# A change to a kernel

A Trainium2 kernel in Tile for eight cores. Each change is traced through the code before it is run; then its result is given, and at the end why.

## The inputs

From the reference program:

~~~python
D_MODEL = 1024
BATCH = 1
SEQ = 512
DEPTH = 2
CHUNK = 64
EPS = 1e-6
ROPE_THETA = 10000.0
A_WIDTH = 512
A_GROUPS = 4
A_GROUP_DIM = A_WIDTH // A_GROUPS
A_BLOCK = 128
B_HEADS = 4
B_HEAD_DIM = 128
B_WIDTH = B_HEADS * B_HEAD_DIM
IDX_HEADS = 8
IDX_DIM = 64
TOPK_MAX = 256
Q_BLOCK = 128
SPLIT_SIZES = (A_WIDTH, A_WIDTH, A_WIDTH,
               B_WIDTH, B_WIDTH, B_WIDTH, B_WIDTH,
               IDX_HEADS * IDX_DIM, IDX_DIM, IDX_HEADS,
               D_MODEL, D_MODEL)
IN_WIDTH = sum(SPLIT_SIZES)
kernel_name = "hybrid_gmlp_dsa_gated_trunk"
_drawn_inputs = setup_float32
def setup_float32(seed: int = 0) -> dict:
    key = jax.random.key(0)
    ks = jax.random.split(key, 16)
    f32 = jnp.float32
    nrm = lambda k, shape, scale: jax.random.normal(k, shape, f32) * scale
    return {
        "x": jax.random.normal(ks[0], (BATCH, SEQ, D_MODEL), f32),
        "norm_g": 1.0 + nrm(ks[1], (DEPTH, D_MODEL), 0.02),
        "w_in": nrm(ks[2], (DEPTH, D_MODEL, IN_WIDTH), D_MODEL ** -0.5),
        "gate_b": nrm(ks[3], (DEPTH, 2, D_MODEL), 0.02),
        "a_ln_g": 1.0 + nrm(ks[4], (DEPTH, A_WIDTH), 0.02),
        "a_ln_b": nrm(ks[5], (DEPTH, A_WIDTH), 0.02),
        "a_ws": nrm(ks[6], (DEPTH, A_GROUPS, A_BLOCK, A_BLOCK), A_BLOCK ** -0.5),
        "a_bs": 1.0 + nrm(ks[7], (DEPTH, A_GROUPS, A_BLOCK), 0.02),
        "q_norm_g": 1.0 + nrm(ks[8], (DEPTH, B_HEAD_DIM), 0.02),
        "k_norm_g": 1.0 + nrm(ks[9], (DEPTH, B_HEAD_DIM), 0.02),
        "w_oa": nrm(ks[10], (DEPTH, A_WIDTH, D_MODEL), A_WIDTH ** -0.5),
        "w_ob": nrm(ks[11], (DEPTH, B_WIDTH, D_MODEL), B_WIDTH ** -0.5),
        "w_out": nrm(ks[12], (DEPTH, D_MODEL, D_MODEL), D_MODEL ** -0.5),
    }
def setup_float32(seed=0):
    import zlib
    import numpy as np
    out = dict(_drawn_inputs(seed))
    spreads = {}
    factors = {'norm_g': 3.473,
     'gate_b': 8.0,
     'a_ln_g': 8.0,
     'a_ln_b': 8.0,
     'a_bs': 8.0,
     'q_norm_g': 8.0,
     'k_norm_g': 8.0}
    for name, (base, spread) in spreads.items():
        noise = np.random.default_rng([zlib.crc32(name.encode()), seed]).standard_normal(out[name].shape)
        drawn = base * np.exp(spread * noise) if base else spread * noise
        out[name] = __import__('jax').numpy.asarray(drawn.astype(out[name].dtype))
    for name, factor in factors.items():
        out[name] = (out[name] * factor).astype(out[name].dtype)
    return out
def setup_inputs():
    return {k: jnp.asarray(v).astype(jnp.bfloat16) for k, v in setup_float32(0).items()}
~~~

## The kernel

This version passes the check below.

~~~python
import numpy as np
import ml_dtypes
import concourse.bass as bass
from concourse import mybir
from concourse.kernels.custom_comms.operand import get_peer_info
from concourse.libnrt import ArmIdentity
AF = mybir.ActivationFunctionType
ALU = mybir.AluOpType
AX = mybir.AxisListType
BF = mybir.dt.bfloat16
F16 = mybir.dt.float16
F32 = mybir.dt.float32
EPS = 1e-6
NEG = -1.0e30
NEGT = -1.0e29
GONE = -3.0e38
GROUPS = [list(range(8))]
C_U, C_V, C_Z, C_BQ, C_BK, C_BV, C_BZ, C_IQ, C_GA, C_GB = (
    0, 512, 1024, 1536, 2048, 2560, 3072, 3584, 4168, 5192)
def input_shard_spec():
    return {"x": (None, ("core_a", "core_b", "hbm"), None)}
def _tables():
    pos = np.arange(512, dtype=np.float32)
    def rope(dim):
        inv = (10000.0 ** (-np.arange(0, dim, 2, dtype=np.float32) / dim)).astype(np.float32)
        ang = pos[:, None] * inv[None, :]
        return np.cos(ang).astype(np.float32), np.sin(ang).astype(np.float32)
    ci, si = rope(64)
    cq, sq = rope(128)
    core = np.zeros((8, 128, 136), np.float32)
    p = np.arange(128)
    f = p % 32
    sgn = np.where((p % 64) < 32, -1.0, 1.0).astype(np.float32)
    chunk = (p[:, None] // 64) * 4 + np.arange(4)[None, :]
    for c in range(8):
        rows = slice(64 * c, 64 * c + 64)
        core[c, :, 0:64] = ci[rows, :][:, f].T
        core[c, :, 64:128] = si[rows, :][:, f].T * sgn[:, None]
        core[c, :, 128] = np.where((c % 2 == 0) & (p >= 64), 0.0, 1.0)
        core[c, c // 4, 130] = 1.0
        core[c, :, 131:135] = np.where(chunk > c, NEG, 0.0)
    rq = np.zeros((128, 2, 4, 64), np.float32)
    for n in range(4):
        rq[:, 0, n, :] = cq[128 * n:128 * n + 128]
        rq[:, 1, n, :] = sq[128 * n:128 * n + 128]
    return core, rq.reshape(128, 512).astype(np.float16)
class InOrder:
    def __init__(self, tc, eng):
        self.tc, self.eng, self.last = tc, eng, None
    def chain(self, ins):
        if self.last is not None:
            after(self.tc, ins, self.last, mybir.DependencyClass.NoSync)
        self.last = ins
    def __getattr__(self, name):
        fn = getattr(self.eng, name)
        def call(*args, **kw):
            i = fn(*args, **kw)
            self.chain(i.ins)
            return i
        return call
def after(tc, later, earlier, kind=mybir.DependencyClass.Sync):
    reason = mybir.DependencyReason.DATA if kind == mybir.DependencyClass.Sync else mybir.DependencyReason.SCHED_ONLY
    tc.add_manual_dep(later, earlier.name, mybir.DependencyInfo(kind, reason))
def kernel(tc, ins, outs):
    nc = tc.nc
    out = outs[0]
    core_np, rq_np = _tables()
    core_t = nc.inline_tensor(core_np, "t_core")
    rq_t = nc.inline_tensor(rq_np, "t_rq")
    pid = nc.sync.partition_id()
    pida = nc.scalar.partition_id()
    V, A, G, T, S = (InOrder(tc, e) for e in (nc.vector, nc.scalar, nc.gpsimd, nc.tensor, nc.sync))
    with tc.sbuf_pool(name="sb", bufs=1) as sb, tc.sbuf_pool(name="wk", bufs=1) as wk, tc.psum_pool(name="ps", bufs=8) as ps:
        def bank(shape, dt=F32, tag="t"):
            return ps.tile(shape, dt, name="bk_" + tag, tag=tag, bufs={"c": 4, "t": 3, "s": 1}[tag])
        def st(shape, dt, name):
            return sb.tile(shape, dt, name=name)
        def bc(ap, shape):
            return ap.to_broadcast(shape)
        G_ = [None]
        def load(t, src):
            i = S.dma_start(out=t, in_=src)
            if G_[0] is not None:
                after(tc, i.ins, G_[0])
        xn = st([64, 1024], BF, "xn")
        load(xn[:], ins["x"][0])
        vec = st([16, 128], BF, "vec")
        sel = st([128, 2, 2, 64], BF, "sel")
        perm = st([128, 2, 2, 32], BF, "perm")
        qkr = [st([2, 128], BF, f"qkr{l}") for l in range(2)]
        eyeb = st([128, 128], BF, "eyeb")
        eye16 = st([128, 128], F16, "eye16")
        onesb = st([128, 128], BF, "onesb")
        gbr = st([4, 128], BF, "gbr")
        core = st([128, 136], F32, "core")
        adm = st([128, 4], BF, "adm")
        rq = st([128, 2, 4, 64], F16, "rq")
        W = [{}, {}]
        def weights(l):
            d, w = W[l], ins["w_in"][l]
            rows = "(a p) n -> p a n"
            def tile(key, shape, name=None):
                if key not in d:
                    d[key] = wk.tile(shape, BF, name=name or key)
                return d[key]
            def cols(key, col, n, name=None, o=0, tot=None, ks=slice(0, 8)):
                t = tile(key, [128, 8, tot or n], name)
                load(t[:, ks, o:o + n], w[128 * ks.start:128 * ks.stop, col].rearrange(rows, p=128))
            for h in range(2):
                yield lambda h=h: cols("idx", slice(C_IQ, C_IQ + 584), 584, ks=slice(4 * h, 4 * h + 4))
                if l == 0 and h == 0:
                    yield lambda: load(vec[0:16, :], ins["norm_g"][:, :].rearrange("l (k p) -> (l k) p", p=128))
            def small0():
                load(core[:], core_t[bass.ds(pid, 1)].rearrange("o p f -> p (o f)"))
                for l in range(2):
                    load(qkr[l][0:1, :], ins["q_norm_g"][l:l + 1, :])
                    load(qkr[l][1:2, :], ins["k_norm_g"][l:l + 1, :])
                    load(gbr[2 * l:2 * l + 2, :], ins["gate_b"][l].rearrange("a n -> (a n)")[bass.ds(pid * 256, 256)].rearrange("(j p) -> j p", p=128))
            if l == 0:
                yield small0
            cv = bass.ds(pid * 128 + (pid // 4) * (C_BV - C_V - 512) + C_V, 128)
            def small():
                load(rq[:], rq_t[:, :].rearrange("p (a n d) -> p a n d", a=2, n=4))
            yield lambda: cols("vq", bass.ds(pid * 128 + C_BQ, 128), 128, o=128, tot=256)
            if l == 0:
                yield small
            def small2():
                t = tile("ws", [64, 4, 128])
                load(t[:], ins["a_ws"][l, :, bass.ds((pid % 2) * 64, 64), :].rearrange("g i j -> i g j"))
                t = tile("row", [1, 1280])
                load(t[:, 768:1280], ins["a_ln_g"][l:l + 1, :])
                load(t[:, 0:512], ins["a_ln_b"][l:l + 1, :])
                load(t[:, 512:768].rearrange("o (g i) -> o g i", g=4), ins["a_bs"][l:l + 1, :, bass.ds((pid % 2) * 64, 64)])
            yield lambda: cols("vq", cv, 128, tot=256)
            yield lambda: cols("uz", bass.ds(pid * 256 + (pid + 6) // 8 * 512 + pid // 4 * 1536, 256), 256)
            yield small2
            yield lambda: cols("g", bass.ds(pid * 256 + C_GA, 256), 256)
            def ow(key, a, b, n):
                t = tile(key, [128, n, 1024], f"{key}{l}")
                load(t[:, a:b, :], ins[key][l, 128 * a:128 * b, :].rearrange(rows, p=128))
            for h in range(2):
                yield lambda h=h: ow("w_oa", 2 * h, 2 * h + 2, 4)
            for h in range(2):
                yield lambda h=h: ow("w_out", 2 * h, 2 * h + 2, 8)
            for h in range(2):
                yield lambda h=h: ow("w_ob", 2 * h, 2 * h + 2, 4)
            for h in range(2, 4):
                yield lambda h=h: ow("w_out", 2 * h, 2 * h + 2, 8)
        todo = [*weights(0), *weights(1)]
        def pump(n, gate):
            G_[0] = gate.ins if isinstance(gate, bass.BassInstruction) else gate
            for _ in range(n):
                if todo:
                    todo.pop(0)()
        pump(6, None)
        V.memset(onesb[:], 1.0)
        G.affine_select(out=eyeb[:], in_=onesb[:], pattern=[[-1, 128]], compare_op=ALU.is_equal, fill=0.0, base=0, channel_multiplier=1)
        G.tensor_copy(out=eye16[:], in_=eyeb[:])
        ones2 = st([128, 256], BF, "ones2")
        V.memset(ones2[:], 1.0)
        G.affine_select(out=sel[:], in_=ones2[:].rearrange("p (a h j) -> p a h j", a=2, h=2), pattern=[[-64, 2], [0, 2], [-1, 64]], compare_op=ALU.is_equal, fill=0.0, base=0, channel_multiplier=1)
        G.affine_select(out=perm[:], in_=ones2[:, 0:128].rearrange("p (a h j) -> p a h j", a=2, h=2), pattern=[[-64, 2], [32, 2], [-1, 32]], compare_op=ALU.is_equal, fill=0.0, base=-32, channel_multiplier=1)
        selb = sel[:].rearrange("p a h j -> p (a h j)")
        permb = perm[:].rearrange("p a h j -> p (a h j)")
        eyeb, eye16, onesb = eyeb[:], eye16[:], onesb[:]
        ones32 = st([64, 128], F32, "ones32")
        V.memset(ones32[:], 1.0)
        ones16 = st([64, 128], BF, "ones16")
        V.memset(ones16[:], 1.0)
        mhalf = st([128, 4], F32, "mhalf")
        V.memset(mhalf[:], -0.5)
        warm = st([128, 512], BF, "warm")
        V.memset(warm[:], 1.0)
        def heat(dst, n, gate=None):
            for i in range(n):
                m = T.matmul(dst, lhsT=warm[:, 0:128], rhs=warm[:, 0:dst.shape[-1]], start=True, stop=True, skip_group_check=True)
                if gate is not None and i == 0:
                    after(tc, m.ins, gate.ins)
        hb = bank([128, 512], tag="s")
        heat(hb[:], 5)
        xT = st([128, 8, 64], F32, "xT")
        x1 = st([128, 8, 64], F32, "x1T")
        pv = bank([128, 20], BF)
        vecT = st([128, 16], F32, "vecT")
        gbh = st([128, 4], F32, "gbh")
        yA = [st([128, 8, 256], BF, f"yA{q}") for q in range(2)]
        for l in range(2):
            d = W[l]
            def wt(shape, dt, name):
                return wk.tile(shape, dt, name=name)
            kiT = wt([128, 8, 64], F16, "kiT")
            hA = wt([128, 8, 512], F16, "hA")
            vA = wt([128, 8, 512], F16, "vA")
            qA = wt([128, 8, 512], F16, "qA")
            g1 = wt([128, 8, 128], F16, "g1")
            g2 = wt([128, 8, 128], F16, "g2")
            shared = [kiT[:], hA[:], vA[:], qA[:], g1[:], g2[:]] + ([yA[0][:], yA[1][:]] if l else [])
            with tc.collective(replica_groups=GROUPS, shared_outs=shared, sems=len(shared)) as cc:
                def send(i, dst, src, pat):
                    n0 = len(nc.cur_bb.bb.instructions)
                    inc = cc.remote_dma_broadcast_einops(dst[:], src, remote_sem=cc.sems[i], **pat)
                    trig = [t for t in nc.cur_bb.bb.instructions[n0:] if "Trigger" in type(t).__name__][-1]
                    G.chain(trig)
                    cc.wait_inc(cc.sems[i], inc, acquire=[dst[:]])
                    return trig
                GATHER = dict(repeat="R p f -> S p R f")
                hT = wt([128, 8, 64], F16, "hT")
                if l == 0:
                    hi = hT
                    ss = wt([64, 2], F32, "ss")
                    sqj = wt([64, 1024], BF, "sqj")
                    A.activation(out=sqj[:, 0:512], in_=xn[:, 0:512], func=AF.Square, accum_out=ss[:, 0:1])
                    V.scalar_tensor_tensor(out=sqj[:, 512:1024], in0=xn[:, 512:1024], scalar=1.0, in1=xn[:, 512:1024], op0=ALU.mult, op1=ALU.mult, accum_out=ss[:, 1:2])
                    ms = wt([64, 1], F32, "ms")
                    V.tensor_scalar(out=ms[:], in0=ss[:, 1:2], scalar1=1.0 / 1024, scalar2=EPS, op0=ALU.mult, op1=ALU.add)
                    V.scalar_tensor_tensor(out=ms[:], in0=ss[:, 0:1], scalar=1.0 / 1024, in1=ms[:], op0=ALU.mult, op1=ALU.add)
                    rstd = wt([64, 1], F32, "rstd")
                    G.tensor_tensor(out=rstd[:], in0=ms[:], in1=mhalf[0:64, 0:1], op=ALU.pow)
                    heat(hb[:], 5)
                    dg = [wt([64, 64], BF, f"dg{q}") for q in range(2)]
                    V.tensor_scalar(out=dg[0][:], in0=eyeb[0:64, 0:64], scalar1=rstd[:], scalar2=None, op0=ALU.mult)
                    V.scalar_tensor_tensor(out=dg[1][:], in0=eyeb[0:64, 0:64], scalar=rstd[:], in1=dg[0][:], op0=ALU.mult, op1=ALU.subtract)
                    ph = bank([128, 8, 64], tag="c")
                    for k in range(8):
                        for q in range(2):
                            T.matmul(ph[:, k, :], lhsT=xn[:, k * 128:k * 128 + 128], rhs=dg[q][:], start=(q == 0), stop=(q == 1))
                    T.transpose(pv[:, 0:16], vec[0:16, :], eyeb[0:16, 0:16])
                    A.copy(vecT[:, 0:16], pv[:, 0:16])
                    for hf in range(2):
                        o = slice(4 * hf, 4 * hf + 4)
                        V.tensor_tensor(out=hT[:, o, :], in0=ph[:, o, :], in1=bc(vecT[:, o].unsqueeze(2), [128, 4, 64]), op=ALU.mult)
                    T.transpose(pv[:, 16:20], gbr[:], eyeb[0:4, 0:4])
                    V.tensor_scalar(out=gbh[:], in0=pv[:, 16:20], scalar1=0.5, scalar2=None, op0=ALU.mult)
                    V.tensor_copy(adm[:], core[:, 131:135])
                    pr1 = bank([128, 64])
                    for q in range(2):
                        T.matmul(pr1[:], lhsT=ones16[:], rhs=dg[q][:], start=(q == 0), stop=(q == 1))
                    r1b = wt([128, 64], F32, "r1b")
                    A.copy(r1b[:], pr1[:])
                    c12 = wt([64, 2], F32, "c12")
                    gr = wt([128, 8, 64], F32, "gr")
                else:
                    hi = wt([128, 8, 64], F16, "hi")
                    sq = wt([128, 8, 64], BF, "sq")
                    xg = wt([128, 8, 64], F32, "xg")
                    hb = bank([128, 512], tag="s")
                    for hf in range(2):
                        o = slice(4 * hf, 4 * hf + 4)
                        A.activation(out=sq[:, o, :], in_=xT[:, o, :], func=AF.Square)
                        V.tensor_tensor(out=hi[:, o, :], in0=xT[:, o, :], in1=gr[:, o, :], op=ALU.mult)
                        G.tensor_tensor(out=xg[:, o, :], in0=xT[:, o, :], in1=gr[:, o, :], op=ALU.mult)
                    heat(hb[:], 2)
                    pss = bank([64, 1])
                    for k in range(8):
                        T.matmul(pss[:], lhsT=sq[:, k, :], rhs=onesb[:, 0:1], start=(k == 0), stop=(k == 7))
                    ms = wt([64, 1], F32, "ms")
                    rstd = wt([64, 1], F32, "rstd")
                    dg = wt([64, 64], F32, "dg")
                    prs = bank([128, 64])
                wi = d["idx"]
                pk = bank([128, 64], tag="c")
                pi = [bank([128, 136 - 8 * q], tag="c") for q in range(2)]
                def proj(h, *bb):
                    for b in bb:
                        for k in range(4 * h, 4 * h + 4):
                            if b == 0:
                                for s in range(2):
                                    T.matmul(pk[64 * s:64 * s + 64, :], lhsT=wi[:, k, 512:576], rhs=hi[:, k, :], start=(k == 0), stop=(k == 7), skip_group_check=True)
                            elif b < 5:
                                T.matmul(pi[b // 3][:, (b - 1) % 2 * 64:(b - 1) % 2 * 64 + 64], lhsT=wi[:, k, 128 * b - 128:128 * b], rhs=hi[:, k, :], start=(k == 0 and b % 2 == 1), stop=(k == 7), skip_group_check=True)
                            else:
                                for s in range(2):
                                    T.matmul(pi[0][64 * s:64 * s + 64, 128:136], lhsT=hi[:, k, :], rhs=wi[:, k, 576:584], start=False, stop=(k == 7), skip_group_check=True)
                xi = wt([128, 320], F16, "xi")
                t1 = wt([128, 5, 64], F32, "t1")
                t2 = wt([128, 5, 64], F32, "t2")
                qk16 = wt([128, 5, 64], F16, "qk16")
                pkr = bank([128, 64])
                proj(0, 0)
                if l:
                    heat(hb[:], 2)
                else:
                    proj(0, 1, 5, 2, 3, 4)
                proj(1, 0)
                if l:
                    V.tensor_scalar(out=ms[:], in0=pss[:], scalar1=c12[:, 0:1], scalar2=c12[:, 1:2], op0=ALU.mult, op1=ALU.add)
                    G.tensor_tensor(out=rstd[:], in0=ms[:], in1=mhalf[0:64, 0:1], op=ALU.pow)
                    V.tensor_scalar(out=dg[:], in0=eyeb[0:64, 0:64], scalar1=rstd[:], scalar2=None, op0=ALU.mult)
                gs = wt([128, 128], F32, "gs")
                gt = wt([128, 128], F32, "gt")
                qk2 = wt([2, 128], BF, "qk2")
                V.tensor_scalar(out=qk2[:], in0=qkr[l][:], scalar1=core[0:2, 130:131], scalar2=None, op0=ALU.mult)
                A.copy(xi[:, 256:320], pk[:])
                V.tensor_tensor(out=t1[:, 4, :], in0=pk[:], in1=core[:, 0:64], op=ALU.mult)
                if l:
                    proj(0, 1)
                proj(1, 1)
                T.matmul(pkr[:], lhsT=permb, rhs=xi[:, 256:320], start=True, stop=True)
                pgs = bank([128, 128])
                T.matmul(pgs[:], lhsT=onesb[0:2, :], rhs=qk2[:], start=True, stop=True)
                V.tensor_tensor(out=t2[:, 4, :], in0=pkr[:], in1=core[:, 64:128], op=ALU.mult)
                if l:
                    T.matmul(prs[:], lhsT=ones32[:], rhs=dg[:], start=True, stop=True)
                    V.tensor_tensor(out=t1[:, 4, :], in0=t1[:, 4, :], in1=t2[:, 4, :], op=ALU.add)
                    iki = V.tensor_tensor(out=qk16[:, 4, :], in0=t1[:, 4, :], in1=prs[:], op=ALU.mult)
                else:
                    iki = ild = V.tensor_tensor(out=qk16[:, 4, :], in0=t1[:, 4, :], in1=t2[:, 4, :], op=ALU.add)
                for b in (5, 2):
                    if l:
                        proj(0, b)
                    proj(1, b)
                qs = [slice(0, 2), slice(2, 4)]
                def rope(q, t, src, o):
                    V.tensor_tensor(out=t[:, qs[q], :], in0=src[:, 0:128].rearrange("p (b i) -> p b i", b=2), in1=bc(core[:, o:o + 64].unsqueeze(1), [128, 2, 64]), op=ALU.mult)
                A.copy(xi[:, 0:128], pi[0][:, 0:128])
                rope(0, t1, pi[0], 0)
                iw = wt([128, 8], F32, "iw")
                A.copy(iw[:], pi[0][:, 128:136])
                for b in (3, 4):
                    if l:
                        proj(0, b)
                    proj(1, b)
                A.copy(xi[:, 128:256], pi[1][:])
                if l:
                    for hf in range(2):
                        o = slice(4 * hf, 4 * hf + 4)
                        ild = V.tensor_tensor(out=hT[:, o, :], in0=xg[:, o, :], in1=bc(prs[:].unsqueeze(1), [128, 4, 64]), op=ALU.mult)
                send(0, kiT, qk16[:, 4, :], GATHER)
                pump(5 if l == 0 else 6, ild)
                send(1, hA, hT[:].rearrange("p k i -> p (k i)"), GATHER)
                for q in range(2):
                    pir = bank([128, 128], tag="c")
                    heat(hb[:], 2 - q)
                    T.matmul(pir[:], lhsT=permb, rhs=xi[:, 128 * q:128 * q + 128], start=True, stop=True)
                    rope(q, t2, pir, 64)
                    V.tensor_tensor(out=qk16[:, qs[q], :], in0=t1[:, qs[q], :], in1=t2[:, qs[q], :], op=ALU.add)
                    if q == 0:
                        rope(1, t1, pi[1], 0)
                hA4 = hA[:].rearrange("p r (k i) -> p r k i", k=8)
                wd = wt([128, 8, 128], F16, "wd")
                for h in range(8):
                    if h % 2:
                        V.tensor_scalar(out=wd[:, h, :], in0=eye16, scalar1=iw[:, h:h + 1], scalar2=None, op0=ALU.mult)
                    else:
                        A.activation(out=wd[:, h, :], in_=eye16, func=AF.Copy, scale=iw[:, h:h + 1])
                pq = bank([128, 4, 128])
                pvv = bank([128, 4, 128])
                def vqproj(dst, o, rs):
                    for r in rs:
                        p0 = 64 * (r % 2)
                        for k in range(8):
                            T.matmul(dst[p0:p0 + 64, r // 2, :], lhsT=hA4[:, r, k, :], rhs=d["vq"][:, k, o:o + 128], start=(k == 0), stop=(k == 7))
                order = [(0, 2), (1, 3), (4, 6), (5, 7)]
                rl = wt([128, 8, 256], F16, "rl")
                pS2 = bank([128, 512], tag="s")
                pS = pS2[:, 0:256]
                heat(pS2[:], 2)
                T.matmul(pS[:], lhsT=eyeb, rhs=bc(adm[:].unsqueeze(2), [128, 4, 64]), start=True, stop=False)
                for bi, hs in enumerate(order):
                    psc = bank([128, 2, 256], tag="c")
                    s = hs[0] % 2
                    for j, h in enumerate(hs):
                        for kh in range(2):
                            T.matmul(psc[64 * kh:64 * kh + 64, j, :], lhsT=qk16[64 * s:64 * s + 64, h // 2, :],
                                     rhs=kiT[64 * s:64 * s + 64, 4 * kh:4 * kh + 4, :], start=True, stop=True)
                    if bi % 2 == 0:
                        irl = A.activation(out=rl[:, 2 * bi:2 * bi + 2, :], in_=psc[:], func=AF.Relu)
                    else:
                        irl = V.tensor_scalar(out=rl[:, 2 * bi:2 * bi + 2, :], in0=psc[:], scalar1=0.0, scalar2=None, op0=ALU.max)
                for bi in range(4):
                    for j in range(2):
                        T.matmul(pS[:], lhsT=wd[:, order[bi][j], :], rhs=rl[:, 2 * bi + j, :], start=False, stop=(bi == 3 and j == 1))
                m8 = wt([128, 128], F32, "m8")
                sw = wt([128, 128], F32, "sw")
                cur = wt([128, 256], F32, "cur")
                def rounds():
                    for r in range(16):
                        src = pS if r == 0 else cur
                        im = V.max(out=m8[:, 8 * r:8 * r + 8], in_=src[:])
                        if r < 15:
                            V.match_replace(out=cur[:], in_to_replace=m8[:, 8 * r:8 * r + 8], in_values=src[:], imm_value=GONE)
                        yield im
                top = rounds()
                def topk(n):
                    for _ in range(n):
                        im = next(top)
                    return im
                junk1 = wt([128, 1], F32, "junk1")
                A.activation(out=junk1[:], in_=mhalf[:, 0:1], func=AF.Gelu_apprx_tanh)
                A.copy(gs[:], pgs[:])
                A.activation(out=gt[:, 0:64], in_=pgs[:, 64:128], func=AF.Copy, scale=-1.0)
                rg = wt([128, 2, 4, 2, 64], F32, "rg")
                G.tensor_tensor(out=rg[:, 0], in0=bc(rq[:, 0].unsqueeze(2), [128, 4, 2, 64]), in1=bc(gs[:].rearrange("p (t d) -> p t d", t=2).unsqueeze(1), [128, 4, 2, 64]), op=ALU.mult)
                for t, src in enumerate((gt, gs)):
                    G.tensor_tensor(out=rg[:, 1, :, t, :], in0=rq[:, 1], in1=bc(src[:, 0:64].unsqueeze(1), [128, 4, 64]), op=ALU.mult)
                vqproj(pq, 128, range(8))
                vqproj(pvv, 0, range(8))
                xq = wt([128, 4, 2, 64], F32, "xq")
                A.copy(xq[:].rearrange("p n t d -> p n (t d)"), pq[:])
                ss4 = wt([128, 4], F32, "ss4")
                junk = wt([128, 128], F32, "junk")
                for n in range(4):
                    A.activation(out=junk[:], in_=pq[:, n, :], func=AF.Square, accum_out=ss4[:, n:n + 1])
                u1 = wt([128, 4, 2, 64], F16, "u1")
                u2 = wt([128, 4, 2, 64], F16, "u2")
                rs4 = wt([128, 4], F32, "rs4")
                G.tensor_tensor(out=u1[:], in0=xq[:], in1=rg[:, 0], op=ALU.mult)
                G.tensor_scalar(out=ss4[:], in0=ss4[:], scalar1=1.0 / 128, scalar2=EPS, op0=ALU.mult, op1=ALU.add)
                G.tensor_tensor(out=rs4[:], in0=ss4[:], in1=mhalf[:], op=ALU.pow)
                vme = wt([128, 4, 128], F16, "vme")
                ivm = A.copy(vme[:], pvv[:])
                send(2, vA, vme[:].rearrange("p n c -> p (n c)"), GATHER)
                for t in range(2):
                    G.tensor_tensor(out=u2[:, :, t, :], in0=xq[:, :, 1 - t, :], in1=rg[:, 1, :, t, :], op=ALU.mult)
                dq = wt([128, 4, 128], F16, "dq")
                for n in range(4):
                    A.activation(out=dq[:, n, :], in_=eye16, func=AF.Copy, scale=rs4[:, n:n + 1])
                gu = [wt([128, 8, 2, 64], F16, f"gu{q}") for q in range(2)]
                def gate(a):
                    pg = bank([128, 8, 64], tag="c")
                    for k in range(8):
                        lt = d[("g", "uz")[a // 2]][:, k, a % 2 * 128:a % 2 * 128 + 128]
                        T.matmul(pg[:], lhsT=lt, rhs=hA4[:, :, k, :], start=(k == 0), stop=(k == 7))
                    if a < 2:
                        return A.activation(out=gu[1][:, :, a, :], in_=pg[:], func=AF.Tanh, bias=gbh[:, 2 * l + a:2 * l + a + 1], scale=0.5)
                    return A.copy(gu[0][:, :, a - 2, :], pg[:])
                if l == 0:
                    pb = bank([128, 8, 64], BF, tag="c")
                    for k in range(8):
                        T.transpose(pb[:, k, :], xn[:, k * 128:k * 128 + 128], eyeb[0:64, 0:64])
                    A.copy(xT[:], pb[:])
                pw = bank([128, 4, 64], BF)
                for g in range(4):
                    T.transpose(pw[:, g, :], d["ws"][:, g, :], eyeb[0:64, 0:64])
                wT = wt([128, 4, 64], BF, "wT")
                A.activation(out=wT[:], in_=pw[:], func=AF.Copy, scale=core[:, 128:129])
                gate(2)
                ptq = bank([128, 4, 128])
                for n in range(4):
                    for u in (u1, u2):
                        T.matmul(ptq[:, n, :], lhsT=u[:, n].rearrange("p t d -> p (t d)"), rhs=dq[:, n, :], start=(u is u1), stop=(u is u2))
                qT = wt([128, 512], F16, "qT")
                iqt = A.copy(qT[:], ptq[:].rearrange("p n d -> p (n d)"))
                pump(1, iqt)
                send(3, qA, qT[:], GATHER)
                plg = bank([128, 512])
                T.matmul(plg[:], lhsT=onesb[0:1, :], rhs=d["row"][:, 768:1280], start=True, stop=True)
                lng = wt([128, 4, 128], BF, "lng")
                A.copy(lng[:].rearrange("p g c -> p (g c)"), plg[:])
                psr = bank([1, 256])
                T.matmul(psr[:], lhsT=onesb[:, 0:1], rhs=wT[:].rearrange("p g i -> p (g i)"), start=True, stop=True)
                srow = wt([1, 256], F16, "srow")
                A.copy(srow[:], psr[:])
                vA4 = vA[:].rearrange("p r (n c) -> p r n c", n=4)
                gv = [g[:].rearrange("p r (a i) -> p (r a) i", a=2) for g in (g1, g2)]
                vg = wt([128, 512], F32, "vg")
                s1 = wt([128, 4], F32, "s1")
                vsq = wt([128, 512], BF, "vsq")
                vn = wt([128, 512], F16, "vn")
                A.activation(out=vg[:].rearrange("p (r c) -> p r c", r=4), in_=vA4[:, 0:4, bass.ds(pida // 2, 1), :].rearrange("p r o c -> p r (o c)"), func=AF.Gelu_apprx_tanh, accum_out=s1[:, 0:1])
                G.tensor_scalar(out=s1[:, 0:1], in0=s1[:, 0:1], scalar1=-1.0 / 512, scalar2=None, op0=ALU.mult)
                A.activation(out=vsq[:], in_=vg[:], func=AF.Square, bias=s1[:, 0:1], accum_out=s1[:, 1:2])
                G.tensor_scalar(out=s1[:, 1:2], in0=s1[:, 1:2], scalar1=1.0 / 512, scalar2=EPS, op0=ALU.mult, op1=ALU.add)
                G.tensor_tensor(out=s1[:, 2:3], in0=s1[:, 1:2], in1=mhalf[:, 0:1], op=ALU.pow)
                G.tensor_tensor(out=s1[:, 3:4], in0=s1[:, 0:1], in1=s1[:, 2:3], op=ALU.mult)
                ig = gate(3)
                pump(1 if l == 0 else 2, ig)
                send(4, g1, gu[0][:].rearrange("p s a i -> p s (a i)"), dict(rearrange="R p S f -> S p R f"))
                topk(8)
                for o in range(2):
                    A.copy(sw[64 * o:64 * o + 64, 0:64], m8[64 - 64 * o:128 - 64 * o, 0:64])
                A.activation(out=vn[:], in_=vg[:], func=AF.Identity, scale=s1[:, 2:3], bias=s1[:, 3:4])
                qo = wt([128, 4, 64], F16, "qo")
                A.copy(qo[:], qA[:, 0:4, bass.ds(pida * 64, 64)])
                pm = bank([128, 4, 64])
                T.matmul(pm[:], lhsT=onesb[0:1, :], rhs=d["row"][:, 512:768], start=True, stop=False, skip_group_check=True)
                for g in range(4):
                    T.matmul(pm[:, g, :], lhsT=d["row"][:, 128 * g:128 * g + 128], rhs=srow[:, 64 * g:64 * g + 64], start=False, stop=False, skip_group_check=True)
                gate(0)
                vn2 = wt([128, 4, 128], F16, "vn2")
                G.tensor_tensor(out=vn2[:], in0=vn[:].rearrange("p (g c) -> p g c", g=4), in1=lng[:], op=ALU.mult)
                ug = wt([128, 4, 64], F16, "ug")
                zt = wt([128, 4, 64], F16, "zt")
                usz = wt([128, 4, 64], F16, "usz")
                zs = wt([128, 4, 64], F32, "zs")
                zu = wt([128, 4, 64], F32, "zu")
                A.activation(out=ug[:], in_=gv[0][:, 0:4, :], func=AF.Gelu_apprx_tanh)
                A.activation(out=zt[:], in_=gv[0][:, 4:8, :], func=AF.Tanh, scale=0.5)
                igt = gate(1)
                A.activation(out=zs[:], in_=gv[0][:, 8:12, :], func=AF.Tanh, scale=0.5)
                G.tensor_tensor(out=usz[:], in0=ug[:], in1=gv[0][:, 4:8, :], op=ALU.mult)
                pump(5 if l == 0 else 2, igt)
                send(5, g2, gu[1][:].rearrange("p s a i -> p s (a i)"), dict(rearrange="R p S f -> S p R f"))
                G.tensor_tensor(out=zu[:], in0=zs[:], in1=gv[0][:, 8:12, :], op=ALU.mult)
                G.tensor_tensor(out=zs[:], in0=zu[:], in1=gv[0][:, 8:12, :], op=ALU.add)
                if l == 0:
                    G.tensor_tensor(out=gr[:], in0=bc(vecT[:, 8:16].unsqueeze(2), [128, 8, 64]), in1=bc(r1b[:].unsqueeze(1), [128, 8, 64]), op=ALU.mult)
                    G.tensor_tensor(out=c12[:, 1:2], in0=rstd[:], in1=rstd[:], op=ALU.mult)
                    G.tensor_scalar(out=c12[:, 0:1], in0=c12[:, 1:2], scalar1=1.0 / 1024, scalar2=None, op0=ALU.mult)
                    G.tensor_scalar(out=c12[:, 1:2], in0=c12[:, 1:2], scalar1=EPS, scalar2=None, op0=ALU.mult)
                    for q in range(2):
                        G.memset(yA[q][:], 0.0)
                px = [bank([128, 4, 64], tag="c") for _ in range(2)]
                L = [bank([128, 512], tag="c") for _ in range(2)]
                for hp in range(2):
                    for j in range(2):
                        T.matmul(L[hp][64 * j:64 * j + 64, :], lhsT=qo[:, 2 * hp + j, :], rhs=qA[:, 4 + 2 * hp + j, :], start=True, stop=False, skip_group_check=True)
                for g in range(4):
                    T.matmul(pm[:, g, :], lhsT=vn2[:, g, :], rhs=wT[:, g, :], start=False, stop=True, skip_group_check=True)
                heat(px[0][:].rearrange("p b i -> p (b i)"), 2)
                topk(6)
                im = topk(1)
                mix = wt([128, 4, 64], F16, "mix")
                im = topk(1)
                for o in range(2):
                    V.tensor_copy(sw[64 * o:64 * o + 64, 64:128], m8[64 - 64 * o:128 - 64 * o, 64:128])
                mm = wt([128, 128], F32, "mm")
                V.scalar_tensor_tensor(out=mm[:], in0=m8[:], scalar=NEGT, in1=sw[:, ::-1], op0=ALU.max, op1=ALU.max)
                thr = wt([128, 1], F32, "thr")
                V.tensor_reduce(out=thr[:], in_=mm[:], axis=AX.X, op=ALU.min)
                mb = wt([128, 256], BF, "mb")
                imb = V.tensor_scalar(out=mb[:], in0=pS[:], scalar1=thr[:], scalar2=NEG, op0=ALU.is_lt, op1=ALU.mult)
                pump(4, imb)
                sc = 128 ** -0.5
                P = wt([128, 2, 512], F16, "P")
                mx = wt([128, 2], F32, "mx")
                nb = wt([128, 2], F32, "nb")
                zz = wt([128, 2], F32, "zz")
                rz = wt([128, 2], F32, "rz")
                ya = wt([128, 4, 64], F16, "ya")
                poa = bank([128, 8, 64])
                m1 = wt([128, 8, 64], F16, "m1")
                def outp(m, last, kk, bb=range(8)):
                    for b in bb:
                        for k in kk:
                            T.matmul(px[b // 4][:, b % 4, :], lhsT=d["w_out"][:, k, 128 * b:128 * b + 128], rhs=m[:, k, :], start=(not last and b % 4 == 0 and k == 0), stop=(last and k == 7), skip_group_check=True)
                for hp in range(2):
                    for kh in range(2):
                        T.matmul(L[hp][:, 256 * kh:256 * kh + 256], lhsT=selb[:, 128 * kh:128 * kh + 128], rhs=mb[:], start=False, stop=(kh == 1), skip_group_check=True)
                V.scalar_tensor_tensor(out=mix[:], in0=zt[:], scalar=1.0, in1=pm[:], op0=ALU.add, op1=ALU.mult)
                V.scalar_tensor_tensor(out=ya[:], in0=mix[:], scalar=1.0 / 32, in1=usz[:], op0=ALU.mult, op1=ALU.mult)
                for b in range(8):
                    for k in range(4):
                        T.matmul(poa[:, b, :], lhsT=d["w_oa"][:, k, 128 * b:128 * b + 128], rhs=ya[:, k, :], start=(k == 0), stop=(k == 3))
                for hp in range(2):
                    V.reduce_max(out=mx[:, hp:hp + 1], in_=L[hp][:], axis=AX.X)
                    V.tensor_scalar(out=nb[:, hp:hp + 1], in0=mx[:, hp:hp + 1], scalar1=-sc, scalar2=None, op0=ALU.mult)
                    A.activation(out=P[:, hp, :], in_=L[hp][:], func=AF.Exp, scale=sc, bias=nb[:, hp:hp + 1], accum_out=zz[:, hp:hp + 1])
                def gated(dst, p, a, hf):
                    o = slice(4 * hf, 4 * hf + 4)
                    return V.scalar_tensor_tensor(out=dst[:, o, :], in0=gv[1][:, 8 * a + 4 * hf:8 * a + 4 * hf + 4, :], scalar=1.0, in1=p, op0=ALU.add, op1=ALU.mult)
                dz = wt([128, 2, 128], F16, "dz")
                PT = wt([128, 2, 4, 128], F16, "PT")
                po = bank([128, 4, 64], tag="s")
                yb = wt([128, 4, 64], F16, "yb")
                for hp in range(2):
                    pt = bank([128, 4, 128], F16)
                    for n in range(4):
                        T.transpose(pt[:, n, :], P[:, hp, 128 * n:128 * n + 128], eye16)
                    A.copy(PT[:, hp], pt[:])
                    V.reciprocal(out=rz[:, hp:hp + 1], in_=zz[:, hp:hp + 1])
                    V.tensor_scalar(out=dz[:, hp, :], in0=eyeb, scalar1=rz[:, hp:hp + 1], scalar2=None, op0=ALU.mult)
                    gated(m1, poa[:, 4 * hp:4 * hp + 4, :], 0, hp)
                    if hp == 0:
                        outp(m1, False, range(1))
                rzb = bank([128, 2, 128])
                for hp in range(2):
                    for j in range(2):
                        h = 2 * hp + j
                        for n in range(4):
                            T.matmul(po[:, h, :], lhsT=vA4[:, 4 + h, n, :], rhs=PT[:, hp, n, 64 * j:64 * j + 64], start=(h == 0 and n == 0), stop=(n == 3), skip_group_check=True)
                    if hp == 0:
                        T.matmul(rzb[:], lhsT=onesb, rhs=dz[:], start=True, stop=True)
                        V.tensor_tensor(out=zs[:], in0=zs[:], in1=rzb[:].rearrange("p a (h i) -> p (a h) i", h=2), op=ALU.mult)
                        outp(m1, False, range(1, 3))
                V.scalar_tensor_tensor(out=yb[:], in0=po[:], scalar=1.0 / 32, in1=zs[:], op0=ALU.mult, op1=ALU.mult)
                outp(m1, False, range(3, 4 if l == 0 else 8))
                pob = [bank([128, 4, 64], tag="c") for _ in range(2)]
                m2 = wt([128, 8, 64], F16, "m2")
                for hf in range(2):
                    for b in range(4):
                        for k in range(4):
                            T.matmul(pob[hf][:, b, :], lhsT=d["w_ob"][:, k, 512 * hf + 128 * b:512 * hf + 128 * b + 128], rhs=yb[:, k, :], start=(k == 0), stop=(k == 3))
                    gated(m2, pob[hf][:], 1, hf)
                if l == 0:
                    outp(m2, True, range(4))
                    outp(m1, False, range(4, 6))
                    outp(m2, True, range(4, 6))
                    for hf in range(2):
                        outp(m1, False, range(6, 8), range(4 * hf, 4 * hf + 4))
                        outp(m2, True, range(6, 8), range(4 * hf, 4 * hf + 4))
                        V.scalar_tensor_tensor(out=x1[:, 4 * hf:4 * hf + 4, :], in0=px[hf][:], scalar=8.0, in1=xT[:, 4 * hf:4 * hf + 4, :], op0=ALU.mult, op1=ALU.add)
                    xT = x1
                else:
                    ids = [ArmIdentity(k, n=512) for k in range(512)]
                    place = {(a.node_id_4, a.logical): a.pa for a in ids}
                    to = {int(a): get_peer_info(a.pa, place[a.node_id_4, a.logical - a.logical % 8]) for a in ids}
                    yT = wt([128, 8, 64], BF, "yT")
                    yo = wt([128, 2, 256], BF, "yo")
                    pyo = [bank([128, 256], BF) for _ in range(2)]
                    def rows(q):
                        for b in range(4):
                            T.transpose(pyo[q][64 * (b // 2):64 * (b // 2) + 64, 128 * (b % 2):128 * (b % 2) + 128], yT[:, 4 * q + b, :], eyeb)
                        V.tensor_copy(yo[:, q, :], pyo[q][:])
                    def merged(q, kk):
                        outp(m2, True, kk, range(4 * q, 4 * q + 4))
                        if kk.stop == 8:
                            V.scalar_tensor_tensor(out=yT[:, 4 * q:4 * q + 4, :], in0=px[q][:], scalar=8.0, in1=xT[:, 4 * q:4 * q + 4, :], op0=ALU.mult, op1=ALU.add)
                    merged(0, range(4))
                    merged(0, range(4, 8))
                    merged(1, range(4))
                    rows(0)
                    merged(1, range(4, 8))
                    rows(1)
                    for arm in tc.SwitchCoreId([mybir.EngineType.Pool], n=512):
                        me = arm.logical % 8
                        p = to[int(arm)]
                        for q in range(2):
                            cc.remote_dma(yA[q][:, me, :], yo[:, q, :], remote_sem=cc.sems[6 + q], pid=p.peer_pid, routing_id=p.peer_routing_id, dma_engine_mask=p.peer_dma_mask)
                        if me == 0:
                            total = sum(bin(to[int(arm) // 8 * 8 + i].peer_dma_mask).count("1") for i in range(8))
                            cc.wait_inc(cc.sems[6], total, acquire=[yA[0][:]])
                    for arm in tc.SwitchCoreId([mybir.EngineType.Pool], n=512):
                        if arm.logical % 8 == 0:
                            cc.wait_inc(cc.sems[7], total, acquire=[yA[1][:]])
        for q in range(2):
            for hf in range(2):
                S.dma_start(out=out[0, :, 512 * q + 256 * hf:512 * q + 256 * hf + 256].rearrange("(r i) c -> i r c", r=8), in_=yA[q][64 * hf:64 * hf + 64, :, :])
~~~

## The check

Each version is built for the chip and then run in the instruction-level simulator with its race detector on. The run must end, and the outputs must be finite and agree with the reference within bounds. A version can fail by a data race, a semaphore race, a deadlock, NaN or inf, wrong values, a read of memory that it has not written, or a refusal by the build. The simulator fills memory that was never written with NaN and refuses most reads of bytes that still belong to an earlier tile. Tile gives a tile its slot at its first write; tiles of one tag take their slots in the order in which the code first writes them, while other ready work may be reordered; a deadlock over slots is found when the kernel is built. The race detector takes semaphore waits and drains, with what follows from them, as order. Queue order serves between TensorE's matmuls and transposes, except in the row-tile case below; on another engine it does not order a compute instruction's write after an earlier compute instruction's read, whatever the distance. It also counts as data races, when nothing orders them, two engines on one PSUM bank and 32-partition quadrant, reads included; two matmuls from different row tiles of one tiling mode into one bank and quadrant; and two Pool instructions in which different Q7 cores both read or both write the same 16 partitions, the cores being counted from each operand's start partition. A wait on an engine's compute instruction covers its earlier compute instructions. Most reads of SBUF or PSUM bytes last written under another tensor's name are refused, padding included.

## Change 1, to the kernel above

~~~diff
--- before.py
+++ after.py
@@ -87,7 +87,7 @@
         vec = st([16, 128], BF, "vec")
         sel = st([128, 2, 2, 64], BF, "sel")
         perm = st([128, 2, 2, 32], BF, "perm")
-        qkr = [st([2, 128], BF, f"qkr{l}") for l in range(2)]
+        qkr = st([2, 2, 128], BF, "qkr")
         eyeb = st([128, 128], BF, "eyeb")
         eye16 = st([128, 128], F16, "eye16")
         onesb = st([128, 128], BF, "onesb")
@@ -112,10 +112,9 @@
                     yield lambda: load(vec[0:16, :], ins["norm_g"][:, :].rearrange("l (k p) -> (l k) p", p=128))
             def small0():
                 load(core[:], core_t[bass.ds(pid, 1)].rearrange("o p f -> p (o f)"))
-                for l in range(2):
-                    load(qkr[l][0:1, :], ins["q_norm_g"][l:l + 1, :])
-                    load(qkr[l][1:2, :], ins["k_norm_g"][l:l + 1, :])
-                    load(gbr[2 * l:2 * l + 2, :], ins["gate_b"][l].rearrange("a n -> (a n)")[bass.ds(pid * 256, 256)].rearrange("(j p) -> j p", p=128))
+                load(qkr[0:1, :, :], ins["q_norm_g"][:, :])
+                load(qkr[1:2, :, :], ins["k_norm_g"][:, :])
+                load(gbr[:].rearrange("(l j) p -> l j p", l=2), ins["gate_b"].rearrange("l a n -> l (a n)")[:, bass.ds(pid * 256, 256)].rearrange("l (j p) -> l j p", p=128))
             if l == 0:
                 yield small0
             cv = bass.ds(pid * 128 + (pid // 4) * (C_BV - C_V - 512) + C_V, 128)
@@ -216,7 +215,7 @@
                     V.scalar_tensor_tensor(out=ms[:], in0=ss[:, 0:1], scalar=1.0 / 1024, in1=ms[:], op0=ALU.mult, op1=ALU.add)
                     rstd = wt([64, 1], F32, "rstd")
                     G.tensor_tensor(out=rstd[:], in0=ms[:], in1=mhalf[0:64, 0:1], op=ALU.pow)
-                    heat(hb[:], 5)
+                    heat(hb[:], 6)
                     dg = [wt([64, 64], BF, f"dg{q}") for q in range(2)]
                     V.tensor_scalar(out=dg[0][:], in0=eyeb[0:64, 0:64], scalar1=rstd[:], scalar2=None, op0=ALU.mult)
                     V.scalar_tensor_tensor(out=dg[1][:], in0=eyeb[0:64, 0:64], scalar=rstd[:], in1=dg[0][:], op0=ALU.mult, op1=ALU.subtract)
@@ -229,14 +228,6 @@
                     for hf in range(2):
                         o = slice(4 * hf, 4 * hf + 4)
                         V.tensor_tensor(out=hT[:, o, :], in0=ph[:, o, :], in1=bc(vecT[:, o].unsqueeze(2), [128, 4, 64]), op=ALU.mult)
-                    T.transpose(pv[:, 16:20], gbr[:], eyeb[0:4, 0:4])
-                    V.tensor_scalar(out=gbh[:], in0=pv[:, 16:20], scalar1=0.5, scalar2=None, op0=ALU.mult)
-                    V.tensor_copy(adm[:], core[:, 131:135])
-                    pr1 = bank([128, 64])
-                    for q in range(2):
-                        T.matmul(pr1[:], lhsT=ones16[:], rhs=dg[q][:], start=(q == 0), stop=(q == 1))
-                    r1b = wt([128, 64], F32, "r1b")
-                    A.copy(r1b[:], pr1[:])
                     c12 = wt([64, 2], F32, "c12")
                     gr = wt([128, 8, 64], F32, "gr")
                 else:
@@ -289,7 +280,7 @@
                 gs = wt([128, 128], F32, "gs")
                 gt = wt([128, 128], F32, "gt")
                 qk2 = wt([2, 128], BF, "qk2")
-                V.tensor_scalar(out=qk2[:], in0=qkr[l][:], scalar1=core[0:2, 130:131], scalar2=None, op0=ALU.mult)
+                V.tensor_scalar(out=qk2[:], in0=qkr[:, l, :], scalar1=core[0:2, 130:131], scalar2=None, op0=ALU.mult)
                 A.copy(xi[:, 256:320], pk[:])
                 V.tensor_tensor(out=t1[:, 4, :], in0=pk[:], in1=core[:, 0:64], op=ALU.mult)
                 if l:
@@ -298,6 +289,15 @@
                 T.matmul(pkr[:], lhsT=permb, rhs=xi[:, 256:320], start=True, stop=True)
                 pgs = bank([128, 128])
                 T.matmul(pgs[:], lhsT=onesb[0:2, :], rhs=qk2[:], start=True, stop=True)
+                if l == 0:
+                    pr1 = bank([128, 64], tag="c")
+                    for q in range(2):
+                        T.matmul(pr1[:], lhsT=ones16[:], rhs=dg[q][:], start=(q == 0), stop=(q == 1))
+                    r1b = wt([128, 64], F32, "r1b")
+                    A.copy(r1b[:], pr1[:])
+                    T.transpose(pv[:, 16:20], gbr[:], eyeb[0:4, 0:4])
+                    V.tensor_scalar(out=gbh[:], in0=pv[:, 16:20], scalar1=0.5, scalar2=None, op0=ALU.mult)
+                    V.tensor_copy(adm[:], core[:, 131:135])
                 V.tensor_tensor(out=t2[:, 4, :], in0=pkr[:], in1=core[:, 64:128], op=ALU.mult)
                 if l:
                     T.matmul(prs[:], lhsT=ones32[:], rhs=dg[:], start=True, stop=True)
~~~

### Trace

1. The diff, hunk by hunk.
- Two tiles `qkr0`, `qkr1` of [2, 128] become one tile `qkr` of [2, 2, 128] BF, 512 bytes a partition.
- `small0` goes from six small loads plus `core` to three plus `core`: two into `qkr`, and one into `gbr` viewed as `l j p`.
- The second `heat(hb[:], 5)` of layer 0 becomes 6.
- The `gbr` transpose, `gbh`, `adm`, `pr1` and `r1b` leave the layer 0 prologue.
- `qk2` reads `qkr[:, l, :]`.
- The moved block returns after the `pgs` matmul under `if l == 0`, with `pr1` now on tag "c" (four banks) where it was on "t" (three banks).

2. `qkr` as a compute operand. `qkr[:, l, :]` has two partitions from dim 0 and 128 contiguous elements at offset 128·l. The output `qk2` is [2, 128], and the scalar `core[0:2, 130:131]` starts on partition 0 as well. Partition 0 must hold the q gains and partition 1 the k gains, l-major, which is what the loads intend. For l = 1 it reads elements 128..255, inside the tile. The operand is legal.

3. The `qkr` loads: do their two sides agree? `load(qkr[0:1, :, :], ins["q_norm_g"][:, :])` has a destination of shape [1, 2, 128] and a source of shape [2, 128]. Both hold 256 elements in the same order, and in memory the copy is one 512-byte run. The ranks differ, however: three dims against two, with a leading 1 against a leading 2. The removed lines had [1, 128] on both sides. The other loads bring their views to equal shape: `a_bs` rearranges its destination to `o g i` against `[l:l+1, :, ds]`, and `core` folds its source with `"o p f -> p (o f)"`. No printed line shows that a copy accepts unequal shapes, and none shows the builder's test. This stays open as a possible refusal.

4. The `gbr` load. The destination is `gbr[:].rearrange("(l j) p -> l j p", l=2)`. With a row of 128 elements its pattern is [2 rows, 2], [1 row, 2], [1, 128]. Dim 0 steps two partitions, and the second dim steps one whole partition. The source is [2048, 2], [128, 2], [1, 128] from `pid * 256`; its outer two dims cannot merge, since 2·128 is not 2048. Both sides have shape [2, 2, 128].

5. Is that destination a legal SBUF walk? The Trainium skill, on DMA rules for kernel authors, says that an SBUF-side pattern whose non-leading dim steps whole partitions mis-addresses: the partition comes from dim 0 alone, and later steps run on inside that partition's row. By hand: (l=0, j=0) goes to partition 0, bytes 0..255. (0, 1) should go to partition 1, but goes to partition 0, bytes 256..511, past the 256-byte row of `gbr`. (1, 0) goes to partition 2, and (1, 1) goes past the row of partition 2. Partitions 1 and 3 then get nothing.

6. Does another line cover partitions 1 and 3? The old loop wrote `gbr[2*l:2*l+2]`, a plain two-partition slice, and it is deleted. No memset of `gbr` exists. `T.transpose(pv[:, 16:20], gbr[:], ...)` reads all four partitions. Could the destination's two outer dims be merged into [1 row, 4]? Nothing printed merges them, so the walk likely keeps l and j apart. The skill exempts a destination walked through a shape register; nothing printed uses one for `gbr`. So the load is either refused as an illegal partition walk, or it leaves `gbr` partly unwritten and spills into its neighbour, unless the checks here follow flat indexing, in which case the values land right.

7. Tag "c" in layer 0. First writes run `ph`, `pk`, `pi[0]`, `pi[1]`: four banks. `pr1` is fifth and needs the bank of `ph`, whose last readers are the two V multiplies into `hT`. These stand earlier on V and need only `ph` and `vecT`. The bank frees. Then the two `pir` tiles need banks; those of `pk` (readers: the `xi` copy and `t1[:, 4]`) and `pr1` (reader: the `r1b` copy) are free by then, all these readers being earlier in their queues. `psc` 0 can take the bank of `pi[0]`, whose readers (`xi`, `rope(0, t1, ...)`, `iw`) are also earlier. `psc` 1 can take the bank of the first `pir` or of `pi[1]`, both last read by V in the q=0 trip. No cycle. Near the end `L[0]`, `L[1]`, `px[0]`, `px[1]` hold the four, and `pob` takes the banks of `L` as they are freed after the exponentials.

8. Tag "t" in layer 0: `pv`, `pkr`, `pgs` fill three banks. `pv` now lives until the moved `gbh` read. The next tile, `pq`, is first written well after that, and T reaches the transpose before it. In the moved block T runs `pgs`, `pr1`, the transpose; V runs `t1[:, 4]`, `gbh`, `adm`, `t2[:, 4]`; A runs the `xi` copy, then `r1b`. Each waits only on earlier work or loads, so there is no deadlock.

9. Races in the moved block. The transpose writes `pv[:, 16:20]` in the bank that A read for `vecT`; both accesses name `pv`, so Tile's bank tracking orders them. `pr1` from K = 64 rows follows the V reads of `ph`; a later tile in the bank of `pr1` follows A's read of it. Each reuse passes through a reader on another engine, hence a semaphore.

10. Names and uses. In layer 0 `dg` is still the list, so `dg[q]` holds. `adm` is written before the `pS` matmul, `gbh` before `gate(0)` and `gate(1)`, `r1b` before `gr`. The extra `heat` rewrites `hb`, whose contents nothing reads.

11. Weighing. The PSUM moves and the reordering close. Two points in `small0` do not: the unequal ranks for `qkr`, met first and at build, and the `gbr` destination whose second dim steps partitions. Both would show as a refusal while the kernel is built; if the `gbr` walk is built and followed as the chip does it, a read of unwritten `gbr` partitions comes next. A pass needs the builder to match by element count and the simulator to take the flat reading. The forecast is a build refusal, with real room for a pass.

Verdict before the run: the build refuses it (chance of passing: 30 in 100).

### Result

The version read memory that it had not written, or went out of bounds.

~~~text
concourse.bass_interp.WorkerFailure: Worker process crashed during simulation: 1 (exit code 1), 2 (exit code 1), 3 (exit code 1), 4 (exit code 1), 5 (exit code 1), 6 (exit code 1), 7 (exit code 1), 8 (exit code 1)
Worker 1 raised ValueError: gbr_116: access pattern [[256, 2], [1, 256]] at element offset 0, with 2-byte elements, spans bytes [0, 512) of each partition, counted from the tensor's first byte there, but the tensor's bytes there are [0, 256). On trn2 a run past the end does not wrap into the next partition: it lands on whatever is allocated after the tensor in the same one. Keep the access inside the tensor, or allocate one tensor that covers the whole range
(The other workers' errors are in this exception's `raised`, and on stderr.)
~~~

## Trying a fix

Steps 5 and 6 found this fault. The message's [[256, 2], [1, 256]] at offset 0 is the `(l j) p -> l j p` view of `gbr`: 256 elements of 2 bytes span [0, 512) on each partition, while `gbr` holds [0, 256). The build let it through; the simulator's bounds check refused it. One plain two-partition load per layer supplies legal walks.

~~~diff
--- before.py
+++ after.py
@@ -115,5 +115,6 @@
                 load(qkr[0:1, :, :], ins["q_norm_g"][:, :])
                 load(qkr[1:2, :, :], ins["k_norm_g"][:, :])
-                load(gbr[:].rearrange("(l j) p -> l j p", l=2), ins["gate_b"].rearrange("l a n -> l (a n)")[:, bass.ds(pid * 256, 256)].rearrange("l (j p) -> l j p", p=128))
+                for l in range(2):
+                    load(gbr[2 * l:2 * l + 2, :], ins["gate_b"][l].rearrange("a n -> (a n)")[bass.ds(pid * 256, 256)].rearrange("(j p) -> j p", p=128))
             if l == 0:
                 yield small0
~~~

Each restored load starts on partition 0 or 2 and steps one partition in dim 0 with 128 elements inside the row, so all four partitions are written and nothing spills. The build already took the `qkr` loads of unequal rank, and their bytes agree in order. The loop variable stays local to `small0`. The remaining risk is a second fault in the moved block, whose slot order on tags "c" and "t" traced clean, or in the row tiles around `pr1`. Chance of passing: 85 in 100.

The patched version passed the check.

The run confirms that the per-layer `gbr` loads cure the fault, and that the rest of the change passes with them, the `qkr` loads of unequal rank included; the patched version was not run on a chip. The patch gives up the merged `gate_b` load, so `small0` issues four small loads plus `core`. No other printed load shows the slip. The moved block, the tag of `pr1` and the sixth `heat` matmul were not tested alone.

## Why change 1 failed

A partition of an SBUF access comes from dim 0 alone, and a run must end inside its tensor's row. The Trainium skill's DMA page says both; the message says the second. Before the change each load of `gbr` named a two-row slice, so rows were dim 0. By that page a chip would put half of the gate biases over whatever follows `gbr`, and the transpose would read two rows unwritten.

The trace in hindsight. Steps 4 to 6 found the line and the right bytes; step 11 gave the wrong outcome. It ranked a build refusal first, although the skill rule cited in step 5 says that such a pattern builds, runs and mis-addresses, and that neuron-cc rejects only the plain transposed form. This form is not that one, and its inner two dims fold into one run past the row, so an out-of-bounds access was the forecast to make. Step 11's second branch was off too: the run stopped at the load's own access, not at a later read of unwritten `gbr` partitions.

Step 4 tested only whether the outer two dims merge. The inner two merge on both sides, since the `j` step equals the 128 elements of `p`. That makes the access the page's other case as well, a run past the tensor's end.

Step 3 left the shapes of `load(qkr[0:1, :, :], ins["q_norm_g"][:, :])` open, and step 11 named them as the refusal met first. The patched version keeps this line and passes, so it is no fault.

To carry over. When several small loads are merged into one, write out the SBUF side as step and count per dim, fold contiguous dims, and compare each partition's run with the row's bytes. A later dim that crosses rows stays in its partition, and by the skill page it builds unless it is the plain transposed form; only a destination walked through a shape register is exempt.
